# A change to a kernel

A Trainium2 kernel in raw Bass. Each change is traced through the code before it is run; then its result is given, and at the end why.

## The inputs

From the reference program:

~~~python
D_MODEL = 1024
BATCH = 1
SEQ = 256
DEPTH = 2
N_META = 16
BLK = 128
PAD = BLK - N_META
ROPE_THETA = 10000.0
EPS = 1e-6
NEG = -1e30
FOX_HEADS = 8
FOX_DH = 64
MLA_HEADS = 8
MLA_NOPE = 64
MLA_ROPE = 32
MLA_V = 64
MLA_QLORA = 384
MLA_KVLORA = 256
SWA_HEADS = 8
SWA_KV_HEADS = 2
SWA_DH = 64
WINDOW = 128
BRANCH_W = 512
N_BRANCH = 3
SPLIT_SIZES = (
    FOX_HEADS * FOX_DH, FOX_HEADS * FOX_DH, FOX_HEADS * FOX_DH, FOX_HEADS, BRANCH_W,
    MLA_QLORA, MLA_KVLORA, MLA_ROPE, BRANCH_W,
    SWA_HEADS * SWA_DH, SWA_KV_HEADS * SWA_DH, SWA_KV_HEADS * SWA_DH, BRANCH_W,
    N_BRANCH * D_MODEL,
)
N_IN = sum(SPLIT_SIZES)
MIX_W = D_MODEL // 4
N_BRANCH_2 = 4
CHUNK = 64
ROPE_BASE = 10000.0
CONV_K = 4
RET_HEADS = 4
RET_DK = MIX_W // RET_HEADS
RET_DV = MIX_W // RET_HEADS
SSD_HEADS = 4
SSD_P = MIX_W // SSD_HEADS
SSD_N = 128
SSD_GROUPS = 2
SSD_CONV_CH = MIX_W + 2 * SSD_GROUPS * SSD_N
GLA_HEADS = 4
GLA_DK = MIX_W // (2 * GLA_HEADS)
GLA_DV = MIX_W // GLA_HEADS
def setup_inputs(seed=0):
    out = dict(first_inputs(seed))
    for name, value in second_inputs(seed + 1).items():
        if name != "x":
            out[name + "_2"] = value
    return out
def setup_inputs(seed=0):
    import zlib
    import numpy as np
    out = dict(_drawn_inputs(seed))
    spreads = {}
    factors = {'norm_g': 3.106,
     'g_cq': 8.0,
     'g_ckv': 6.299,
     'sinks': 5.607,
     'ret_norm_g_2': 20.437,
     'ssd_conv_b_2': 3.099,
     'ssd_norm_g_2': 11.948,
     'gla_b_alpha_2': 3.5,
     'gla_norm_g_2': 21.0,
     'ml_conv_b_2': 7.532,
     'ml_b_i_2': 64.0,
     'ml_norm_g_2': 22.315,
     'final_norm_g_2': 7.742,
     'ffn_norm_g_2': 6.651}
    for name, (base, spread) in spreads.items():
        noise = np.random.default_rng([zlib.crc32(name.encode()), seed]).standard_normal(out[name].shape)
        drawn = base * np.exp(spread * noise) if base else spread * noise
        out[name] = jnp.asarray(drawn.astype(out[name].dtype))
    for name, factor in factors.items():
        out[name] = (out[name] * factor).astype(out[name].dtype)
    return out
~~~

## The kernel

This version passes the check below. Parts that the changes do not touch are left out, as marked.

~~~python
from contextlib import ExitStack
import numpy as np
import concourse.bass as bass
from concourse import mybir
F32 = mybir.dt.float32
F32R = mybir.dt.float32r
U32 = mybir.dt.uint32
ALU = mybir.AluOpType
ACT = mybir.ActivationFunctionType
AX = mybir.AxisListType
P = 128
D = 1024
KT = D // P
DEPTH = 2
META = 16
# ... lines 16 to 40 left out
def constants():
    f = np.float32
    cols, parts = {}, []
    def put(name, a):
        full = np.zeros((P, a.shape[1]), f)
        full[:a.shape[0]] = a
        at = sum(x.shape[1] for x in parts)
# ... lines 48 to 77 left out
    first = sum(x.shape[1] for x in parts)
# ... lines 79 to 86 left out
    put("first", np.tile(np.arange(8, 0, -1, dtype=f), (P, 1)))
# ... lines 88 to 93 left out
def build(nc, a, consts, out, events):
    ccols, _, c_shared, c_first = constants()
    with ExitStack() as ctx:
# ... lines 97 to 113 left out
        mem_high = ctx.enter_context(nc.sbuf_tensor("mem_high", [P, limit - n_low], F32))
# ... lines 115 to 121 left out
        def carve(*shape):
            n = int(np.prod(shape))
            top[0] += n
            first = top[0] - n
# ... lines 126 to 151 left out
        sq = carve(KT, TA)
        rstd = carve(2, TA)
        eps = carve(4)
        cs = carve(c_shared)
        par = carve(80)
        tsc = carve(4, TA)
        asc = carve(4, TA)
# ... lines 159 to 187 left out
        T = SEQ
        c_all = sum(n for _, n in ccols.values())
        gates2, gates2_r = carve_both(32, T)
# ... lines 191 to 217 left out
        sum2 = carve(8, T)
# ... lines 219 to 284 left out
        banks = [ctx.enter_context(nc.psum_tensor(f"bank{i}", [P, 512], F32)) for i in range(8)]
        ACC = banks[0:2]
        SB = banks[2:4]
        TB = banks[4:6]
        XB = banks[6]
# ... lines 290 to 297 left out
        def sig(name, *key, by=1):
            s = family(name)
            counts[name] += by
            new[(name, *key)] = counts[name]
            value_of[0] = s, counts[name]
            return s, by
        def at(name, *key):
            return family(name), events.get((name, *key), 1)
        w_loaded = [family(f"w_loaded{i}") for i in range(NSLOT)]
        block = ctx.enter_context(nc.Block())
        unit = {}
# ... lines 309 to 312 left out
        tiles = []
# ... lines 314 to 319 left out
        def full(eng, *name):
            n = unit[name]
            eng.wait_ge(*at(f"acc_full{n % 2}", *name))
            return ACC[n % 2]
        def free(*name):
            n = unit[name]
            s = family(f"acc_free{n % 2}")
            value_of[0] = s, n // 2 + 1
            return s, 1
        def evacuated(*name):
            n = unit[name]
            return family(f"acc_free{n % 2}"), n // 2 + 1
# ... lines 332 to 409 left out
        rope_no = {name: i for i, (name, _) in enumerate(R)}
# ... lines 411 to 413 left out
        NORM_SETS = (((0, 1), (2,)), ((3, 4), (5, 6)))
        NORMED = ((0, 1), (2, 3))
        GATED = ((0, 1), (1, 0), (1, 1))
        ORDER2 = (0, 1, 3, 2)
        def scores2(pe, l, i):
# ... lines 419 to 427 left out
            for c, j0, i0 in ((0, 0, 0), (256, P, P)):
                ins = pe.matmul(SB[g % 2][:, c:c + T - i0], k_[:, j0:j0 + P], q_[:, i0:T], start=True, stop=True)
            if m:
                row = (rowa, None, rowm)[m - 1]
                for c, i0 in ((0, 0), (256, P)):
                    ins = pe.matmul(TB[g % 2][:, c:c + T - i0], const("sel", 4)[:, hd * P:(hd + 1) * P],
                                    row[0:4, i0:T], start=True, stop=True)
            ins.then_inc(*sig("s2_full", g))
# ... lines 436 to 441 stand in the diff
            m, pair = ORDER2[i // 4], i % 4 // 2
            g, own = 8 * l + i // 2, pair_bank(i // 2)
            for hd in (i, i + 1):
                if m != 2:
                    pe.wait_ge(*at("a_ready", 12 * l + hd))
            if g >= 1:
                pe.wait_ge(*at("o2_read", g - (2 if own is XB else 1)))
            for bank in (own, XB)[:1 + (m == 3)]:
                if bank is own or m == 3:
                    for t, c, i0 in ((0, 0, 0), (1, 256, P)):
                        for p in range(2):
                            hd = 2 * pair + p
                            w = agla[:, hd, :] if m == 2 else aw[(i + p) % 4]
                            v = vtok[:, m, t, 64 * hd:64 * hd + 64] if bank is own else const("ones")[:, 0:64]
                            ins = pe.matmul(bank[64 * p:64 * p + 64, i0:T], v, w[:, c:c + T - i0],
# ... lines 457 to 461 left out
        def levels2(pe, l, n):
# ... lines 463 to 467 left out
            for t in range(2 if n < 8 else 1):
                for hd in range(4):
                    k_, q_ = lk[n % 2][32 * hd:32 * hd + 32, :], lq[n % 2][32 * hd:32 * hd + 32, :]
                    q0 = t * P if n < 8 else P
                    ins = pe.matmul((*SB, *TB)[hd][:, t * P:(t + 1) * P], k_[:, t * P:(t + 1) * P], q_[:, q0:q0 + P],
                                    start=True, stop=True)
            ins.then_inc(*sig("level_full", l, n))
        YB = [*SB, *TB]
        UB = [(XB, OB), (ACC[0], ACC[1])]
        STEPS = [(2 * c, 2) for c in range(10)] + [(20, 1), (21, 1)]
        def up_parts(F, m):
            c, (f0, nf) = next((c, s_) for c, s_ in enumerate(STEPS) if s_[0] <= F < s_[0] + s_[1])
# ... lines 480 to 484 left out
        def down_parts(F):
            c, f = next((c, F - f0) for c, (f0, nf) in enumerate(STEPS) if f0 <= F < f0 + nf)
            return c, *(v[c % 3][:, 4096 + f * D:4096 + (f + 1) * D] for v in (mring, mring_r))
        def mlp(pe, l, total):
            def down(c):
                f0, nf = STEPS[c]
                for F in range(f0, f0 + nf):
# ... lines 492 to 495 left out
                    for j in range(KT):
                        for i, (w_, a_) in enumerate(((high, a_h), (low, a_h), (high, a_l))):
# ... lines 498 to 501 left out
            for c, (f0, nf) in enumerate(STEPS):
                for f in range(nf):
# ... lines 504 to 509 left out
                    if F == 1:
                        pe.wait_ge(*evacuated("wo2", l, KT - 2))
                        pe.wait_ge(*evacuated("wo2", l, KT - 1))
# ... lines 513 to 519 left out
                    for m, k, i in order:
                        if F == 0 and (m, k, i) == (0, 0, 1):
                            total(TB[1], ("ffn", l), sq[:, 0, :], T)
# ... lines 523 to 535 left out
        def transposes(pe, g):
# ... lines 537 to 541 left out
            p, bank, side = sm[g % 2], TB[g % 2], XB[0:META, 2 * P * (g % 2):2 * P * (g % 2 + 1)]
            for q0, nq in TT:
                if not q0 and c:
                    continue
                ins = pe.transpose(bank[0:min(P, q0 + nq), q0:q0 + nq], p[0:nq, c:c + min(P, q0 + nq)],
# ... lines 547 to 549 left out
                if q0 > META:
                    ins = pe.transpose(bank[:, TA:TA + P], p[:, c + P:c + 2 * P], const("ident"))
# ... lines 552 to 597 left out
        def moe_pe(pe, logit, open_group):
# ... lines 599 to 614 left out
            bank = open_group(("place",))
# ... lines 616 to 618 left out
            ins.then_inc(*sig(f"acc_full{unit['place',] % 2}", "place"))
            pe.wait_ge(*evacuated("place"))
# ... lines 621 to 757 left out
        def moe_act(act):
            A, cp = nc.scalar.activation, nc.scalar.copy
            act.wait_ge(*at("token_sums", 0))
            A(token_root, XB[:, 0:2], ACT.Sqrt, bias=eps[:, 0:1], scale=1.0 / D).then_inc(*sig("token_root", 0))
# ... lines 762 to 786 left out
            def y_high(p, e):
                for j in range(2):
# ... lines 789 to 792 left out
                    cp(ye_h[0:CAP, 512 * j:512 * j + 512], SB[j][0:CAP, :]).then_inc(family("m_y_high"), 1)
# ... lines 794 to 833 left out
        def moe_dve(dve, st):
            V = nc.vector
            S3, TS, TTn = V.scalar_tensor_tensor, V.tensor_scalar, V.tensor_tensor
# ... lines 837 to 868 left out
            def tokens_low(c):
                for t in range(2):
                    part = slice(512 * c, 512 * c + 512)
# ... lines 872 to 913 left out
            def y_low(p, e):
                for j in range(2):
                    part = slice(512 * j, 512 * j + 512)
                    dve.wait_ge(family("m_y_high"), p * 2 * EXPERTS + 2 * e + j + 1)
                    TTn(ye_l[0:CAP, part], SB[j][0:CAP, :], ye_f[0:CAP, part], ALU.subtract).then_inc(family("m_y_low"), 1)
# ... lines 919 to 976 left out
        def _(pe):
            def open_group(name):
                n = unit[name] = len(unit)
                if n >= 2:
                    old = next(k for k, v in unit.items() if v == n - 2)
                    pe.wait_ge(*evacuated(*old))
                return ACC[n % 2]
# ... lines 984 to 991 left out
            def gemm(name, mms, out, chunk=None):
                bank = open_group(name)
                for i, (lhsT, rhs) in enumerate(mms):
                    ins = pe.matmul(out(bank), lhsT, rhs, start=(i == 0), stop=(i == len(mms) - 1))
                ins.then_inc(*sig(f"acc_full{unit[name] % 2}", *name))
# ... lines 997 to 1006 left out
            def split_pieces(src, kt, c, cuts):
                n, first = len(chunks), len(tiles)
# ... lines 1009 to 1014 left out
            def gemm3(name, ch, c0, m, operands, out, slots=tuple(range(KT)), key=None, src=(hh, hl), half=None):
                n, first, high, low = ch
                tile = max(i for i in range(first, len(tiles)) if tiles[i][1] < c0 + m)
                if tile > seen[0]:
                    pe.wait_ge(*at("w_split", tile))
                    seen[0] = tile
                bank = ACC[unit[name] % 2] if half else open_group(name)
# ... lines 1022 to 1041 left out
            def gemm3_two(names, ch, cols, m, lo, n, key, src=(hh, hl), between=None):
                first, high, low = ch[1:]
                tile = max(i for i in range(first, len(tiles)) if tiles[i][1] < cols[1] + m)
                two = [open_group(name) for name in names]
                kinds = ((high, src[0], "h_high"), (low, src[0], None), (high, src[1], "h_ready"))
                for part in ((0, 1), (2,)):
                    if part == (2,) and between:
                        between()
                    for name, bank, c0 in zip(names, two, cols):
# ... lines 1051 to 1061 left out
                        if part == (2,):
                            ins.then_inc(*sig(f"acc_full{unit[name] % 2}", *name))
# ... lines 1064 to 1070 left out
            def total(bank, key, acc, n):
                pe.wait_ge(*at("squares_added", key, bank is OB))
                pe.matmul(bank[:, 0:n], const("ones"), acc[:, 0:n], start=True, stop=True)\
                    .then_inc(*sig("sum_full", bank is OB, key))
# ... lines 1075 to 1081 left out
            for j in range(KT):
                bank = open_group(("xt", j))
# ... lines 1084 to 1086 left out
                ins.then_inc(*sig(f"acc_full{j % 2}", "xt", j))
            def rope2(name):
                pe.wait_ge(*evacuated(*name))
                gemm(("rot", *name), [(const("rot64"), asc[:, rope_tile(name), 0:T])], lambda b: b[:, 0:T])
            for l in range(DEPTH):
# ... lines 1092 to 1123 left out
                for j in range(4):
# ... lines 1125 to 1127 left out
                    if j == 1:
                        if l == 0:
                            pe.wait_ge(*at("tables1"))
                        pe.wait_ge(*evacuated("kr", l))
                        gemm(("krr", l), [(const("rot32", 32)[:, 0:32], asc[0:32, 3, :])], lambda b: b[0:32, 0:TA])
                        pe.wait_ge(*evacuated("cq", l, 4))
# ... lines 1134 to 1138 left out
                def rope_group(name, m, mat, lo=m0):
                    pe.wait_ge(*evacuated(*name))
# ... lines 1141 to 1170 left out
                for t, (t0, nt) in enumerate(KEYS):
                    gemm3(("mv", l, t), ch, 512, 512, lambda w_, h_: (h_[:, t0:t0 + nt], w_), lambda b: b[0:nt, 0:512],
                          slots=(3, 4), src=low_rank[1:])
                pe.wait_ge(*evacuated("mv", l, 2))
# ... lines 1175 to 1177 left out
                for i in range(24):
# ... lines 1179 to 1185 left out
                    for t0, nt in TT[m0 > 0:]:
                        ins = pe.matmul(SB[g % 2][0:nt, c:c + t0 + nt], q[0:K, hd, t0:t0 + nt],
# ... lines 1188 to 1211 left out
                phase_end.append(len(tiles))
# ... lines 1213 to 1218 left out
            for l in range(DEPTH):
                def totals():
                    total(XB, ("mix", l), tsc[:, 0, :] if l == 0 else sq[:, 0, :], T)
                    if l == 0:
                        total(OB, ("mix", l), sq[:, 0, :], T)
# ... lines 1224 to 1251 left out
                for j in range(6):
# ... lines 1253 to 1255 left out
                    if j == 0:
                        pe.wait_ge(*evacuated("ga", l))
# ... lines 1258 to 1279 left out
                bank = open_group(("rt", l))
                for t in range(2):
                    ins = pe.transpose(bank[:, 68 * t:68 * t + 68], rows[0:68, t * P:(t + 1) * P], const("ident", 68)[:, 0:68])
                ins.then_inc(*sig(f"acc_full{unit['rt', l] % 2}", "rt", l))
                pe.wait_ge(*at("conv_ready", l, 1))
                for t in range(2):
                    bank = open_group(("sxt", l, t))
                    for j in range(2):
                        ins = pe.transpose(bank[:, j * P:(j + 1) * P], conv[:, j, t * P:(t + 1) * P], const("ident"))
# ... lines 1289 to 1304 stand in the diff
                    scores2(pe, l, i)
                    gate_units(1)
                    if i == 11:
                        norm_sums(0)
                    if i >= 2 and i % 2 == 0:
                        pv2(pe, l, i - 2)
# ... lines 1311 to 1320 left out
                for n in range(4):
                    for j in range(KT):
# ... lines 1323 to 1326 left out
                        gemm3(("br2", l, n, j // 2), ch, j % 4 * P, P, lambda w_, h_: (w_, h_[:, 0:T]),
# ... lines 1328 to 1331 left out
                for j in range(KT):
                    if j % 2 == 0:
                        ch = split_chunk(a["w_out_2"], l, j * P, (j + 2) * P)
                    feat3(("wo2", l, j), ch, j % 2 * P, P, T, key=None if j else ("merged2", l))
# ... lines 1336 to 1339 left out
                phase_end.append(len(tiles))
# ... lines 1341 to 1346 left out
                else:
                    moe_pe(pe, logit, open_group)
        @block.sync
        def _(sp):
# ... lines 1351 to 1356 left out
            def mlp_step(c):
# ... lines 1358 to 1361 left out
                for m, w in enumerate((a["ffn_w1_2"], a["ffn_w3_2"])):
# ... lines 1363 to 1375 left out
            for n in range(mid):
# ... lines 1377 to 1382 left out
                if n >= params2_from[0]:
                    for dst, src in later[:6]:
                        sp.dma_start(dst, src, allow_slow_non_contiguous=True)\
# ... lines 1386 to 1403 left out
                    .then_inc(*sig("out_stored", by=16))
                sp.wait_ge(*at("dve_scaled", i))
                for n in range(3 * i, 3 * i + 3):
                    sp.wait_ge(family(f"m_raw{n}"), passes_done * (16 * TILES // RAW) + 16)
                sp.dma_start(by_bank(out[0, P:2 * P, :])[:, i], by_bank(ytok[:, 1, :])[:, i]).then_inc(*sig("out_stored", by=16))
            sp.wait_ge(*at("out_stored"))
# ... lines 1410 to 1415 stand in the diff
            pl.settle()
            for i, n in ((2, 384), (3, 256)):
                pl(pool.memset(eps[:, i:i + 1], EPS * n / D))
                pl.settle()
            pl(pool.memset(stat[:, :, :], 0.0))
            pl.settle()
            pl(pool.memset(qf[64:65, :, :], 1.0), sig("memory_set"))
            for l in range(DEPTH):
# ... lines 1424 to 1427 left out
                pl.settle()
                pl(pool.tensor_copy(km[64:96, 1:8, :], km[64:96, 0:1, :].broadcast_to((32, 7, TA))),
                   sig("kr_spread", l))
            pool.wait_ge(*at("pt_act", 24 * DEPTH - 1))
            pool.wait_ge(*at("o_full", 12 * DEPTH - 1))
            pool.dma_start(cs2, consts[:, c_first:c_all]).then_inc(*sig("tables2", by=16))
            for v in (agla, xbc[:, :, 0:3], mqk[:, :, 0:3]):
                pl.settle()
                pl(pool.memset(v, 0.0))
                pl.settle()
# ... lines 1438 to 1448 stand in the diff
            st = Steps(act, "act_own")
            for i, (dst, src) in enumerate(param_dmas[:n1]):
                act.dma_start(dst, src, allow_slow_non_contiguous=True).then_inc(*sig("params" if i else "norm_gains", i, by=16))
            act.dma_start(cs1, consts[:, c_shared:c_first]).then_inc(*sig("tables1", by=16))
            high_no = [0]
            def freed_by(i):
                s_, _, _ = tiles[i]
                if s_ < NHIGH:
                    return -1
                (_, *form, first), (_, *form_old, old), after = splits[s_], splits[s_ - NHIGH], splits[s_ - NHIGH + 1][3]
                return min(old + i - first, after - 1) if form_old == form else after - 1
            def high_parts(until, done=None):
                while high_no[0] < until and (done is None or freed_by(high_no[0]) <= done):
                    i = high_no[0]
                    high_no[0] += 1
                    s_, c0, c1 = tiles[i]
                    n, kt, c, first = splits[s_]
                    if i == first:
# ... lines 1467 to 1478 left out
            def follow(*name):
                full(act, *name)
# ... lines 1481 to 1485 left out
            def root_table():
                st(A(stat[0:1, 1, 14:15], eps[0:1, 0:1], ACT.Sqrt))
            def raw_tile(key, raw, gain, src, k, n):
                st(A(raw[1][:, k, 0:n], src[:, k, 0:n], ACT.Identity, scale=pc(gain, k)), sig("h_high", key, k))
            def square(key, src, k, n):
                st(A(sq[:, k, 0:n], src[:, k, 0:n], ACT.Square), sig("squares", key, k))
# ... lines 1492 to 1497 left out
            def root_of_sum(bank, key, slot, n, least=0):
                act.wait_ge(*at("sum_full", bank is OB, key))
                st(A(rstd[:, slot, 0:n], bank[:, 0:n], ACT.Sqrt, bias=eps[:, least:least + 1], scale=1.0 / D),
                   sig("root_done", slot, key))
            def root(name, slot, dim, n=TA, least=0, lo=0):
                b = full(act, *name)
                st(A(rstd[:, slot, lo:n], b[:, lo:n], ACT.Sqrt, bias=eps[:, least:least + 1], scale=1.0 / dim), free(*name))
            for l in range(DEPTH):
                if l == 0:
                    root_table()
                    act.wait_ge(*at("norm_gains", 0))
                    for k in range(KT):
                        act.wait_ge(*evacuated("xt", k))
# ... lines 1511 to 1516 left out
                else:
                    for k in range(KT):
                        full(act, "wo", l - 1, k)
                        if k < KT - 1:
                            follow("wo", l - 1, k)
                        act.wait_ge(*evacuated("wo", l - 1, k))
# ... lines 1523 to 1525 left out
                def high_some(tiles):
                    for k in tiles:
# ... lines 1528 to 1531 left out
                for j in range(5):
                    b = full(act, "cq", l, j)
                    lo = m0 if j < 3 else 0
                    st(cp(cqkv[:, j, lo:], b[:, lo:TA]))
                    st(A(qw[:, j, lo:], b[:, lo:TA], ACT.Square), free("cq", l, j))
# ... lines 1537 to 1544 left out
                def z_tile(j):
                    b = full(act, "z", l, j)
                    st(A(zs[:, j, m0:], b[:, m0:TA], ACT.Tanh, scale=0.5), sig("z_tanh", l, j))
                    ahead("z", l, j)
                for nm, dst, lo in (("fq", qf, m0), ("fk", kf, 0)):
                    for j in range(4):
                        b = full(act, nm, l, j)
                        st(cp(dst[0:64, 2 * j, lo:], b[0:64, lo:TA]))
                        st(cp(dst[0:64, 2 * j + 1, lo:], b[64:128, lo:TA]), free(nm, l, j))
                        ahead(nm, l, j)
                        if nm == "fk" and j == 1:
                            st.settle()
                            st(A(asc[0:8, 2, :], asc[0:8, 1, :], ACT.Ln, bias=1.0), sig("logf_ln", l))
                    if nm == "fq":
                        act.wait_ge(*evacuated("ff", l))
                        st(A(asc[0:8, 0, :], tsc[0:8, 3, :], ACT.Abs))
                        z_tile(0)
                        st.settle()
                        st(A(asc[0:8, 1, :], asc[0:8, 0, :], ACT.Exp, scale=-1.0))
                for c in range(2):
                    for t, (t0, nt) in enumerate(KEYS):
                        b = full(act, "fv", l, t, c)
                        st(cp(vf[0:nt, t, 256 * c:256 * c + 256], b[0:nt, 0:256]), free("fv", l, t, c))
# ... lines 1568 to 1614 left out
                for i in range(24):
# ... lines 1616 to 1623 left out
                    for t, (t0, nt) in list(enumerate(TT))[m0 > 0:]:
                        n = t0 + nt
                        st(A(sm[g % 2][0:nt, c:c + n], sm[g % 2][0:nt, c:c + n], ACT.Exp, scale=sc,
                             bias=s_[0:nt, 3 + t:4 + t], accum_out=s_[0:nt, 6 + t:7 + t]),
# ... lines 1628 to 1634 left out
                def high_branch(n):
                    act.wait_ge(*at("y_ready", 12 * l + 4 * n + 3))
                    for k, slot in enumerate(branch_slots(n)):
                        high_tile(("branch", l, n), k, zs[:, 4 * n + k, :], slot, TA, m0)
                def high_merged(j):
                    act.wait_ge(*at("merged", l, j))
                    high_tile(("merged", l), j, sq[:, j, :], merged_slot(j), TA, m0)
# ... lines 1642 to 1653 left out
            def raw_mix(l):
# ... lines 1655 to 1663 left out
                for k in range(KT):
                    full(act, "wo", DEPTH - 1, k)
                    if k < KT - 1:
                        follow("wo", DEPTH - 1, k)
                    act.wait_ge(*evacuated("wo", DEPTH - 1, k))
                    raw_and_square(("mix_raw", l), raw2, "final_mix_g", x2, k, T)
                follow("wo", DEPTH - 1, KT - 1)
            def gate2(l, j):
                b = full(act, "gz", l, j)
                st(A(zs2[:, j, :], b[:, 0:T], ACT.Tanh, scale=0.5), free("gz", l, j) if j >= 6 else sig("gz_tanh", l, j))
                ahead("gz", l, j)
            def copy_unit(dst, name, part, scale=1.0):
                b = full(act, *name)
                st(A(dst, b[part, 0:dst.shape[-1]], ACT.Copy, scale=scale), free(*name))
                ahead(*name)
            for l in range(DEPTH):
# ... lines 1680 to 1683 left out
                def high_some(tiles):
                    for k in tiles:
                        act.wait_ge(*at("h_raw", ("mix", l), k))
                        cp(hh[:, k, 0:T], h[:, k, 0:T]).then_inc(*sig("h_high", ("mix", l), k))
                for j, name in enumerate((nm, l, i) for nm in ("rq", "rk") for i in range(2)):
                    copy_unit(asc[:, rope_tile(name), 0:T], name, slice(0, P))
# ... lines 1690 to 1696 left out
                copy_unit(gla_q, ("gq", l), slice(0, P), scale=32 ** -0.5)
                copy_unit(gla_k, ("gk", l), slice(0, P))
                st(A(stat[0:1, 1, 14:15], eps[0:1, 0:1], ACT.Tanh))
# ... lines 1700 to 1709 left out
                def conv_tanh(j):
# ... lines 1711 to 1713 left out
                    st(A(asc[:, 2 + j % 2, 0:T], conv[:, j, :], ACT.Tanh, scale=0.5), sig("conv_tanh", l, j))
# ... lines 1715 to 1720 left out
                act.wait_ge(*evacuated("sdt", l))
                act.wait_ge(*evacuated("al", l))
                for src, dst, n in ((tsc[0:36, 0, 0:T], 0, 36), (lg, 1, P)):
                    st(A(asc[0:n, dst, 0:T], src, ACT.Abs))
                    st.settle()
                    st(A(asc[0:n, dst, 0:T], asc[0:n, dst, 0:T], ACT.Exp, scale=-1.0))
                st(A(stat[0:4, 1, 15:16], pc(f"a_log{l}", parts=4), ACT.Exp))
                st.settle()
                for dst, n in ((0, 36), (1, P)):
                    st(A(asc[0:n, dst, 0:T], asc[0:n, dst, 0:T], ACT.Ln, bias=1.0), sig("ln2", l, dst))
# ... lines 1731 to 1742 left out
                def gate_tanh(n):
                    for _ in range(n):
                        i = gn[0]
                        gn[0] += 1
                        b = full(act, "g2", l, i)
                        st(A(gates2[:, i, :], b[:, 0:T], ACT.Tanh, scale=0.5), free("g2", l, i))
# ... lines 1749 to 1751 left out
                st(A(rowe[0:4, :], rowb[32:36, :], ACT.Exp, scale=-1.0), sig("rowe_ready", l))
                def weight_sums(pair):
                    act.wait_ge(*at("o2_full", 8 * l + pair))
                    st(A(tsc[:, 2 + pair % 2, 0:T], XB[:, 0:T], ACT.Abs), sig("weight_sums", 8 * l + pair))
                def norm_roots(part):
                    act.wait_ge(*at("o2_done", l, part))
# ... lines 1758 to 1768 stand in the diff
                        st(A(v, v, ACT.Exp, scale=-0.5), sig("roots_ready", l, part) if some is NORM_SETS[part][-1] else None)
                for i in range(12):
                    g = 12 * l + i
                    if i >= 4:
                        act.wait_ge(*at("seg_arg", g))
# ... lines 1774 to 1779 left out
                def high_normed(part):
                    for n in NORMED[part]:
# ... lines 1782 to 1811 left out
                def up_high(F, m):
                    if F >= NHIGH:
                        act.wait_ge(*at("up1", F - NHIGH))
                    else:
                        old = splits_before_ffn[0] + F - NHIGH
                        act.wait_ge(*at(*last_use[splits[old][0]]))
                    if F < NSLOT:
                        act.wait_ge(*at(*last_use[chunks_before_ffn[0] + F - NSLOT]))
                    c, raw, _, high, _ = up_parts(F, m)
# ... lines 1821 to 1827 stand in the diff
                        if n == 0 and j == 2:
                            roots_of(1)
                        follow("br2", l, n, j)
                        if (n, j // 2) in GATED:
                            gate_tanh(1)
                        if n == 1 and j == 0:
# ... lines 1834 to 1839 left out
                for k in range(KT):
                    full(act, "wo2", l, k)
                    if l or k < KT - 1:
                        follow("wo2", l, k)
                    act.wait_ge(*evacuated("wo2", l, k))
                    if l:
                        c = pcol2["ffn_g1"][0] + k
                        st(A(gained(k), x2[:, k, :], ACT.Identity, scale=par2[:, c:c + 1]), sig("gained", k))
# ... lines 1848 to 1852 left out
                if l == 0:
# ... lines 1854 to 1861 left out
                    for F in range(NF):
                        act.wait_ge(*at("up_scaled", F))
                        st(A(tanh3[F % 2], hid[F % 2], ACT.Tanh, scale=0.5), sig("up_tanh", F))
# ... lines 1865 to 1874 left out
            st(A(token_root, token_sum, ACT.Sqrt, bias=eps[:, 0:1], scale=1.0 / D), sig("token_root", 1))
            act.wait_ge(*at("token_scale", 1))
            for c in range(2):
                part = ytok[:, 0, 512 * c:512 * c + 512]
                st(A(part, part, ACT.Identity, scale=token_scale[:, 0:1]), sig("act_scaled", c))
        @block.vector
        def _(dve):
            V = nc.vector
            st = Steps(dve, "dve_own")
# ... lines 1884 to 1891 left out
            def add_square(key, k, n, done=None):
                dve.wait_ge(*at("squares", key, k))
                if k:
                    st.settle()
                    st(V.tensor_tensor(sq[:, 0, 0:n], sq[:, 0, 0:n], sq[:, k, 0:n], ALU.add),
                       sig("squares_added", done or key, False) if k == KT - 1 else None)
            def add_weighted(k):
                dve.wait_ge(*at("squares", ("mix_raw", 0), k))
                w = pc("final_w", k)
                if k == 0:
                    st(V.tensor_scalar(tsc[:, 0, 0:T], sq[:, 0, 0:T], w, None, ALU.mult))
                    return
                st.settle()
                st(V.scalar_tensor_tensor(out=tsc[:, 0, 0:T], in0=sq[:, k, 0:T], scalar=w, in1=tsc[:, 0, 0:T], op0=ALU.mult,
                                          op1=ALU.add), sig("squares_added", ("mix", 0), False) if k == KT - 1 else None)
                st(V.tensor_tensor(sq[:, 0, 0:T], sq[:, 0, 0:T], sq[:, k, 0:T], ALU.add),
                   sig("squares_added", ("mix", 0), True) if k == KT - 1 else None)
            for j in range(KT):
                b = full(dve, "xt", j)
                st(V.tensor_copy(x[:, j, :], b[:, 0:TA]), free("xt", j))
            dve.wait_ge(*at("norm_gains", 0))
            def normalise(root, slot, gcol, src, dst, tiles, done, n=TA, d0=0, lo=0, then=None):
# ... lines 1914 to 1917 left out
                for i, k in enumerate(tiles):
                    st(V.scalar_tensor_tensor(out=dst[:, k, lo:n - d0], in0=src[:, k, d0 + lo:n], scalar=pc(gcol, i),
                                              in1=rstd[:, slot, d0 + lo:n], op0=ALU.mult, op1=ALU.mult),
                       done(i) if done else None)
                if then:
                    for k in tiles:
# ... lines 1924 to 1931 left out
            def low_until(until):
                while low_no[0] < until:
                    i = low_no[0]
                    low_no[0] += 1
                    s_, c0, c1 = tiles[i]
# ... lines 1937 to 1940 left out
                    st(V.tensor_tensor(low, raw, high, ALU.subtract), sig("w_split", i))
# ... lines 1942 to 1969 left out
            for l in range(DEPTH):
# ... lines 1971 to 2132 left out
                for n in range(3):
                    for j in range(KT):
                        b = ready("br", l, n, j)
                        if n == 0 and j == 0:
                            dve.wait_ge(*evacuated("g", l, 23))
                        st.settle()
                        dst = sq[:, j, m0:] if n == 0 else tsc[:, j % 4, m0:]
# ... lines 2140 to 2169 left out
            S3, TS, TTn = V.scalar_tensor_tensor, V.tensor_scalar, V.tensor_tensor
# ... lines 2171 to 2197 left out
            def conv_sum(l, j):
                src, nm, jj = (xbc[:, j, :], "ssd", j) if j < 6 else (mqk[:, j - 6, :], "ml", j - 6)
                dve.wait_ge(*(evacuated("xbc", l, j) if j < 6 else evacuated("mqk", l, jj)))
# ... lines 2201 to 2212 left out
            def pair_done(l, pair):
                m, p = ORDER2[pair // 2], pair % 2
                dve.wait_ge(*at("o2_full", 8 * l + pair))
                dst = o2[:, 2 * m + p, :]
# ... lines 2217 to 2219 left out
                elif m == 1:
# ... lines 2221 to 2223 left out
                    st(S3(out=dst, in0=tsc[:, 2, 0:T], scalar=0.5, in1=zs2[:, 2 + p, :], op0=ALU.mult, op1=ALU.mult),
                       done())
                else:
# ... lines 2227 to 2232 left out
                    st(TTn(dst, v, OB[:, 0:T], ALU.mult), done())
            for l in range(DEPTH):
# ... lines 2235 to 2249 left out
                for i, nm in enumerate(("cos64", "sin64")):
                    st(TTn(turned[:, i, :], const(nm)[:, 0:T], rstd[:, 0, 0:T], ALU.mult))
                dve.wait_ge(*evacuated("gq", l))
                st(TTn(gla_q, gla_q, rstd[:, 0, 0:T], ALU.mult))
                low_with("gq", l)
                dve.wait_ge(*evacuated("gk", l))
# ... lines 2256 to 2273 left out
                st(TS(tsc[32:36, 1, 0:T], b[0:4, 0:T], pc(f"b_i{l}", parts=4), None, ALU.add), free("mi", l))
                b = ready("mf", l)
                st(TS(tsc[32:36, 0, 0:T], b[0:4, 0:T], pc(f"b_f2{l}", parts=4), None, ALU.add), free("mf", l))
                low_with("mf", l)
                for j in range(6):
                    conv_sum(l, j)
                    low_with("xbc", l, j)
                    if j == 0:
                        b = ready("al", l)
                        st(TS(lg, b[:, 0:T], pc(f"b_alpha{l}"), None, ALU.add), free("al", l))
# ... lines 2284 to 2286 left out
                st(TS(tsc[0:4, 0, 0:T], b[0:4, 0:T], pc(f"dt_bias{l}", parts=4), None, ALU.add), free("sdt", l))
# ... lines 2288 to 2296 left out
                st(TTn(rows[64:68, :], rowb[0:4, :], asc[0:4, 0, 0:T], ALU.add))
                st(TTn(tsc[32:36, 2, 0:T], rowb[32:36, :], asc[32:36, 0, 0:T], ALU.subtract))
                st(TTn(lx[1], lx[0], asc[:, 1, 0:T], ALU.subtract))
# ... lines 2300 to 2332 left out
                st(V.tensor_copy(cols2[:, :, :], b[:, 0:136].rearrange("p (t c) -> p t c", t=2)), free("rt", l))
                st.settle()
                for t in range(2):
                    b = ready("sxt", l, t)
                    st(S3(out=vtok[:, 1, t, :].rearrange("p (h c) -> p h c", h=4),
                          in0=b[:, 0:256].rearrange("p (h c) -> p h c", h=4), scalar=0.5,
                          in1=cols2[:, t, 64:68].unsqueeze(2).broadcast_to((P, 4, 64)), op0=ALU.mult, op1=ALU.mult),
                       free("sxt", l, t))
                dve.wait_ge(*at("rowe_ready", l))
# ... lines 2342 to 2350 stand in the diff
                            k = 2 if m == 1 else k0 + p
                            dst = zs2[:, j, :] if m == 1 else tsc[:, 2 * (part ^ 1) + p, 0:T]
                            st.settle()
                            st(S3(out=dst, in0=o2[:, j, :], scalar=pc(f"{nm}_g{l}", p), in1=root_places(k, 1)[:, 0, :], op0=ALU.mult,
                                  op1=ALU.mult), sig("y2_ready", l, m) if m == 1 and p else None)
                            if m != 1:
                                st.settle()
                                st(S3(out=zs2[:, j, :], in0=zs2[:, j, :], scalar=1.0 if m == 3 else 0.0, in1=dst,
                                      op0=ALU.add, op1=ALU.mult), sig("y2_ready", l, m) if p else None)
                def low_normed(part):
                    for m in NORMED[part]:
# ... lines 2362 to 2365 left out
                for i in range(12):
# ... lines 2367 to 2370 left out
                    if m == 0:
                        for c, n in ((0, T), (256, P)):
                            st(S3(out=w[:, c:c + n], in0=SB[g % 2][:, c:c + n], scalar=64 ** -0.5,
                                  in1=const("decay")[:, hd * T:hd * T + n], op0=ALU.mult, op1=ALU.mult),
                               sig("a_ready", g) if c else None)
                    else:
                        col = 0 if m == 1 else 32
                        for t, (c, n) in enumerate(((0, T), (256, P))):
                            st(S3(out=seg[g % 2][:, c:c + n], in0=TB[g % 2][:, c:c + n],
# ... lines 2380 to 2382 left out
                        st(S3(out=w[:, :], in0=SB[g % 2][:, 0:W2B], scalar=0.25 if m == 1 else 0.25 * 64 ** -0.5,
                              in1=seg[g % 2][:, :], op0=ALU.mult, op1=ALU.mult), sig("a_ready", g))
                    if l == 0 and i >= 4:
# ... lines 2386 to 2390 left out
                        st(S3(out=x2[:, k, :], in0=x2[:, k, :], scalar=pc("final_g", k), in1=rstd[:, 1, 0:T],
# ... lines 2392 to 2418 left out
                def pick(n):
                    dve.wait_ge(*at("level_full", l, n))
                    last = 3 if n < 8 else 1
                    for hd in range(last + 1):
                        b = (*SB, *TB)[hd]
# ... lines 2424 to 2433 left out
                for n in range(9):
# ... lines 2435 to 2443 left out
                    if n == 1:
                        normed(0)
# ... lines 2446 to 2450 left out
                def low_merged2(j):
                    low_tile(("merged2", l), j, sq[:, j, 0:T], j, T)
                st.settle()
                for n in range(4):
                    for j in range(KT // 2):
                        b = ready("br2", l, n, j)
                        if j == 0:
# ... lines 2458 to 2480 stand in the diff
                for j in range(KT):
                    b = ready("wo2", l, j)
                    st(S3(out=x2[:, j, :], in0=b[:, 0:T], scalar=0.5, in1=x2[:, j, :], op0=ALU.mult, op1=ALU.add),
                       free("wo2", l, j))
                    low_after("wo2", l, j)
# ... lines 2486 to 2496 left out
                if l == 0:
# ... lines 2498 to 2503 left out
                    for F in range(NF):
# ... lines 2505 to 2509 left out
                        st(S3(out=hid[2 + F % 2], in0=u3, scalar=0.5, in1=rstd[:, 0, 0:T], op0=ALU.mult, op1=ALU.mult),
# ... lines 2511 to 2513 left out
                        st(S3(out=act3[F % 2], in0=tanh3[F % 2], scalar=1.0, in1=hid[F % 2], op0=ALU.add, op1=ALU.mult))
# ... lines 2515 to 2534 left out
            for q in range(2):
                st(S3(out=by_bank(ytok[:, 1, :])[:, q], in0=YB[2 + q][:, :].rearrange("p (a c) -> p a c", a=2),
# ... lines 2537 to 2539 left out
def kernel(**inputs):
# ... lines 2541 to 2546 left out
    for m, w in enumerate((w1, w3)):
# ... lines 2548 to 2563 left out
~~~

## The check

Each version is built for the chip and then run in the instruction-level simulator with its race detector on. The run must end, and the outputs must be finite and agree with the reference within bounds. A version can fail by a data race, a semaphore race, a deadlock, NaN or inf, wrong values, a read of memory that it has not written, or a refusal by the build. The simulator fills memory that was never written with NaN and refuses most reads of bytes that still belong to an earlier tile. The race detector takes semaphore waits and drains, with what follows from them, as order. Queue order serves between TensorE's matmuls and transposes, except in the row-tile case below; on another engine it does not order a compute instruction's write after an earlier compute instruction's read, whatever the distance. It also counts as data races, when nothing orders them, two engines on one PSUM bank and 32-partition quadrant, reads included; two matmuls from different row tiles of one tiling mode into one bank and quadrant; and two Pool instructions in which different Q7 cores both read or both write the same 16 partitions, the cores being counted from each operand's start partition. A wait on an engine's compute instruction covers its earlier compute instructions. Most reads of SBUF or PSUM bytes last written under another tensor's name are refused, padding included.

## Change 1, to the kernel above

~~~diff
--- before.py
+++ after.py
@@ -436,6 +436,8 @@
         def root_places(i, n):
             tiles, first = (tsc, i) if i < 2 else (asc, 3) if i == 2 else (asc, i - 3)
             return tiles[:, first:first + n, 0:T]
+        def pair_buffer(q):
+            return (tsc, asc)[q // 2 % 2][:, 2 * (q % 2):2 * (q % 2) + 2, 0:T]
         def pair_bank(pair):
             return XB if pair == 7 else OB
         def pv2(pe, l, i):
@@ -1289,16 +1291,16 @@
                     ins.then_inc(*sig(f"acc_full{unit['sxt', l, t] % 2}", "sxt", l, t))
                 def norm_sums(part):
                     pe.wait_ge(*at("o_squares", l, part))
-                    for some in NORM_SETS[part]:
+                    for i0, some in enumerate(NORM_SETS[part]):
                         name = "ssm", l, some[0]
-                        bank = open_group(name)
+                        bank = SB[i0] if part else open_group(name)
                         for h_, i in enumerate(some):
                             mat, feature_tiles = NORMS[i]
                             for t in feature_tiles:
                                 ins = pe.matmul(bank[:, h_ * T:(h_ + 1) * T], const(mat), squ[:, t, :],
                                                 start=(not h_ and t == feature_tiles[0]), stop=(t == feature_tiles[-1]),
                                                 skip_group_check=True)
-                        ins.then_inc(*sig(f"acc_full{unit[name] % 2}", *name))
+                        ins.then_inc(*(sig("late_sums", *name) if part else sig(f"acc_full{unit[name] % 2}", *name)))
                 for i in range(12):
                     if i in (4, 8):
                         pe.wait_ge(*at("conv_ready", l, 5 if i == 4 else 9))
@@ -1410,6 +1412,15 @@
         @block.gpsimd
         def _(pool):
             pl = Steps(pool, "pool_own")
+            def pairs_added(l):
+                for q in range(11):
+                    n, j = q // 4 + 1, q % 4
+                    v = sq[:, 2 * j:2 * j + 2, 0:T]
+                    pool.wait_ge(*evacuated("br2", l, n, j))
+                    if n > 1:
+                        pool.wait_ge(*at("pair_added", l, q - 4))
+                    pl(pool.tensor_tensor(v, v if n > 1 else sum2[:, 2 * j:2 * j + 2, :], pair_buffer(q), ALU.add),
+                       sig("pair_added", l, q))
             pl(pool.memset(eps[:, 0:1], EPS))
             pl.settle()
             pl(pool.memset(eps[:, 1:2], EPS * EPS))
@@ -1438,11 +1449,13 @@
             pool.wait_ge(*at("merged", DEPTH - 1, KT - 1))
             pl.settle()
             pl(pool.memset(rows, 0.0), sig("memory_set2", 0))
+            pairs_added(0)
             pool.wait_ge(*at("ffn_done"))
             pl.settle()
             for v in (agla, xbc[:, :, 0:3], mqk[:, :, 0:3], rows):
                 pl(pool.memset(v, 0.0), sig("memory_set2", 1) if v is rows else None)
                 pl.settle()
+            pairs_added(1)
         @block.scalar
         def _(act):
             A, cp = nc.scalar.activation, nc.scalar.copy
@@ -1758,11 +1771,13 @@
                     four = slice(4 * part, 4 * part + 4)
                     st(A(squ[:, four, :], o2[:, four, :], ACT.Square), sig("o_squares", l, part))
                 def roots_of(part):
-                    for some in NORM_SETS[part]:
+                    for i0, some in enumerate(NORM_SETS[part]):
                         i, n = some[0], len(some)
-                        b = full(act, "ssm", l, i)
+                        if part:
+                            act.wait_ge(*at("late_sums", "ssm", l, i))
+                        b = SB[i0] if part else full(act, "ssm", l, i)
                         st(A(root_places(i, n), b[:, 0:n * T].rearrange("p (a b) -> p a b", a=n), ACT.Ln,
-                             bias=eps[:, 0:1], scale=1.0 / (256 if i == 2 else 64)), free("ssm", l, i))
+                             bias=eps[:, 0:1], scale=1.0 / (256 if i == 2 else 64)), None if part else free("ssm", l, i))
                     st.settle()
                     for some in NORM_SETS[part]:
                         v = root_places(some[0], len(some))
@@ -1821,7 +1836,7 @@
                     act.wait_ge(*at(f"mlp_w13_{c % 3}", c))
                     st(cp(high, raw), sig("up_high", F, m))
                 def high_merged2(j):
-                    act.wait_ge(*at("merged2", l, j | 1))
+                    act.wait_ge(*(at("pair_added", l, 8 + j // 2) if j < 6 else at("merged2_last", l)))
                     high_tile(("merged2", l), j, sq[:, j, 0:T], j, T)
                 for n in range(4):
                     for j in range(KT // 2):
@@ -2342,9 +2357,9 @@
                 def normed_early(part):
                     st.settle()
                     st(V.tensor_copy(stat[0:1, 0, 14:15], stat[0:1, 0, 13:14]), sig("o2_done", l, part))
-                def normed(part):
+                def normed(part, some=None):
                     dve.wait_ge(*at("roots_ready", l, part))
-                    for m in NORMED[part]:
+                    for m in some or NORMED[part]:
                         nm, k0 = (("ret", 0), ("ssd", 2), ("gla", 3), ("ml", 5))[m]
                         for p in range(2):
                             j = 2 * m + p
@@ -2458,23 +2473,29 @@
                             dve.wait_ge(*evacuated("g2", l, 8 * n + 7))
                         st.settle()
                         two = slice(2 * j, 2 * j + 2)
-                        dst = tsc[:, 2 * (j % 2):2 * (j % 2) + 2, 0:T] if n else sum2[:, two, :]
-                        st(S3(out=dst, in0=gates2[:, n * 8 + 2 * j:n * 8 + 2 * j + 2, :], scalar=1.0,
+                        q = 4 * n + j - 4
+                        if q >= 4:
+                            dve.wait_ge(*at("pair_added", l, q - 4))
+                        st(S3(out=pair_buffer(q) if n else sum2[:, two, :],
+                              in0=gates2[:, n * 8 + 2 * j:n * 8 + 2 * j + 2, :], scalar=1.0,
                               in1=b[:, :].rearrange("p (j c) -> p j c", j=2), op0=ALU.add, op1=ALU.mult), free("br2", l, n, j))
-                        if n:
+                        if q == 11:
                             st.settle()
-                            st(TTn(sq[:, two, 0:T], sq[:, two, 0:T] if n > 1 else sum2[:, two, :], dst, ALU.add),
-                               sig("merged2", l, 2 * j + 1) if n == 3 else None)
+                            st(TTn(sq[:, two, 0:T], sq[:, two, 0:T], pair_buffer(q), ALU.add), sig("merged2_last", l))
                         low_after("br2", l, n, j)
                         if (n, j // 2) in GATED:
                             low_gates(1)
                         if n == 0 and j == 3:
-                            normed(1)
-                        if n == 1 and j == 1:
+                            normed(1, NORMED[1][:1])
+                        if n == 1 and j == 0:
+                            normed(1, NORMED[1][1:])
+                        if n == 1 and j == 2:
                             low_normed(1)
-                        if n == 3 and j:
-                            low_merged2(2 * j - 2)
-                            low_merged2(2 * j - 1)
+                        if n == 3 and j >= 2:
+                            low_merged2(2 * j - 4)
+                            low_merged2(2 * j - 3)
+                low_merged2(4)
+                low_merged2(5)
                 low_merged2(6)
                 low_merged2(7)
                 st(V.tensor_copy(stat[0:1, 0, 14:15], stat[0:1, 0, 13:14]), sig("mix_done", l))
~~~

### Trace

**1. Hunks in order.**
- `pair_buffer(q)`: q%4 = 0,1,2,3 gives tsc[0:2], tsc[2:4], asc[0:2], asc[2:4].
- `norm_sums(1)` leaves the ACC rotation for SB[0] and SB[1], and signals `late_sums`.
- Pool gains `pairs_added(l)`: eleven adds into sq, signalled by `pair_added`.
- `pairs_added(0)` follows the rows memset, and `pairs_added(1)` follows the memsets after `ffn_done`.
- `roots_of(1)` waits on `late_sums` and reads SB. It no longer frees an ACC unit.
- `high_merged2` waits on `pair_added` 8, 9, 10 for j<6, else on `merged2_last`.
- `normed` takes a subset of branches.
- The DVE merge loop writes pair buffers, waits on `pair_added` q-4 from q=4, and does only the q=11 add itself. `normed(1)` is split between (n=0, j=3) and (n=1, j=0). `low_normed(1)` moves to (1, 2), and the `low_merged2` calls move later.

**2. Operand legality on Pool.** `pl(pool.tensor_tensor(v, ..., pair_buffer(q), ALU.add)` has sq, sum2, tsc and asc as operands. `carve` gives sq, sum2, tsc and asc their places in an SBUF allocation. No PSUM operand appears. Every operand spans all partitions, so each Q7 core touches its own sixteen. For n=2, q=4, j=0, the add reads back sq[0:2] written at q=0. The line `pool.wait_ge(*at("pair_added", l, q - 4))` orders that.

**3. Does Pool see complete inputs?** At q=0 Pool waits `evacuated("br2", l, 1, 0)`. That count is raised by DVE's S3, which writes pair_buffer(0). A wait on an engine's compute instruction covers its earlier compute instructions, so the sum2[0:2] write from (n=0, j=0) is covered too. At q=5 the pair is (2, 1), and the same holds for tsc[2:4]. At q=10 it is (3, 2), with asc[0:2]. Pool's inputs are ready in each trip.

**4. Buffer reuse among the pairs.** q=4 writes tsc[0:2], which Pool read at q=0; DVE waits `pair_added` 0 first. q=8 waits on 4. q=11 waits on 7, which also covers Pool's sq[6:8] write at q=7 that DVE's final add reads. Thus `if q >= 4: dve.wait_ge(...)` closes reuse between pair writes. It says nothing about other writers of tsc and asc.

**5. Roots against pair buffers.** `root_places` for part 1: i=3 with n=2 gives asc[0:2], and i=5 with n=2 gives asc[2:4]. Branch m=2 reads k=3,4 and branch m=3 reads k=5,6. The pair writes into asc are q=2 at (1, 2) and q=3 at (1, 3). Both `normed` calls come earlier on DVE, and `st.settle()` stands in front of each S3 of the loop. DVE's root reads are therefore finished before asc is overwritten.

**6. What else does `normed` write?** Is its scratch still clear of the pairs after the split? For m != 1 the line is `dst = ... else tsc[:, 2 * (part ^ 1) + p, 0:T]`. With part=1, part ^ 1 = 0, so p=0 writes tsc[0] and p=1 writes tsc[1]. Those are exactly pair_buffer(0).

The call for m=2 at (n=0, j=3) precedes q=0 on DVE, and `st.settle()` follows before q=0's write. That part is sound.

The call for m=3 now runs at (n=1, j=0). In that trip q = 4*1+0-4 = 0, and DVE does this:
- S3 writes tsc[0:2] and increments acc_free through `free("br2", l, 1, 0)`.
- `low_after("br2", l, 1, 0)` runs, then possibly `low_gates(1)`; (1, 0) is in GATED.
- `normed(1, NORMED[1][1:])` waits `roots_ready`, settles, and S3 writes tsc[0]. It then settles again, updates zs2[6], and does the same with tsc[1].

After that same acc_free increment, Pool starts its q=0 add, which reads tsc[0:2].

**7. Is there an order between Pool's read and DVE's second write?** The needed chain runs from `pair_added` (l, 0) to DVE. DVE's first wait on it is under `if q >= 4`, at q=4, four trips later. `roots_ready` part 1 comes from ACT at (n=0, j=2), before the pair existed. `st.settle()` concerns DVE's own steps. ACT's printed waits on Pool's adds are in `high_merged2`, whose smallest is pair 8. PE's printed merge waits name no `pair_added`. The bodies of `low_after` and `low_gates` are left out. They are unchanged by the diff, while `pair_added` is a new name, so they cannot name it. Pool signals nothing else between `memory_set2` and this add. Nothing orders the pair.

**8. Effect.** Pool reads tsc[0:2] while DVE may overwrite it with normalised branch data. The Trainium skill's architecture page says that engines run in parallel and meet only through semaphores, so issue times cannot serve as order. If Pool is late, sq[0:2] would also be wrong. In any schedule the detector sees a read and a write on two engines with no ordering chain. Before the change the whole `normed(1)` ran at (0, 3) and the pair's reader was DVE itself, so the overlap was harmless.

**9. Late sums in SB.** PE writes SB[0] and SB[1] after `o_squares` part 1. ACT reads them after `late_sums`. `o2_done` follows DVE's preceding work in the queue, and `o_squares` follows `o2_done`. The exact call place of `norm_sums(1)` is left out, so its distance from `level_full` readers cannot be pinned. No fault is shown.

**10. Deadlock.** Pool's q=0 needs only DVE's first n=1 evacuation. DVE at q=4 needs Pool's q=0. ACT's `high_merged2` for 0..5 needs q=8..10, and for 6,7 needs DVE's final add, which does not wait on those high tiles; `low_merged2(0..3)` before it need q=8 and 9. The ACT placement of these calls is partly left out, but no cycle follows from the printed lines. `pairs_added(0)` stands before Pool's `ffn_done` wait, the right side for layer 0.

**11. Ranking.** The unordered overwrite of tsc[0:2] by `normed(1, NORMED[1][1:])` against Pool's q=0 add occurs in layer 0 already and depends on no schedule. Wrong values would be a possible consequence, met later. The forecast is a data race in SBUF.

Verdict before the run: it fails with a data race (chance of passing: 4 in 100).

### Result

The version failed with a data race.

~~~text
RaceCondition: Single-core race (core 0)
WRITE(mem_high) without proper synchronization with prior op READ(mem_high) which is Pool instruction #35, but this WRITE is only synchronized with Pool instructions through #33.
Prior Instruction I-19227 :  PL TensorTensor wait:S[acc_free0]>=163 out=[dt.float32@mem_high_set+2176:[[36367, 128], [272, 2], [1, 256]]] in=[dt.float32@mem_high_set+31030:[[36367, 128], [1, 512]], dt.float32@mem_high_set+5908:[[36367, 128], [272, 2], [1, 256]]] op=AluOpType.add  update:S[pair_added]++1
Current Instruction I-26971 : DVE TensorScalarPtr wait:S[w_split]>=235 out=[dt.float32@mem_high_set+5908:[[36367, 128], [1, 256]]] in=[dt.float32@mem_high_set+3808:[[36367, 128], [1, 256]], dt.float32@mem_high_set+23236:[[36367, 128], [1, 1]], dt.float32@mem_high_set+7540:[[36367, 128], [1, 256]]] op0=AluOpType.mult reverse0=False op1=AluOpType.mult reverse1=False apply_transpose=False is_tensor_scalar_addr=False is_scalar_tensor_tensor=True is_tensor_tensor_scan=False negate_second_output=False  update:S[dve_own]++1
~~~

## Trying a fix

Steps 6 and 7 found this fault: Pool instruction #35 is the q=0 add reading `tsc[0:2]` at 5908. The DVE write to 5908 takes its root from 7540, `asc[2]`, so it is `normed` for m=3, p=0. A repair needs scratch outside `pair_buffer(0)`; `tsc[2:4]` is idle until q=1.

~~~diff
--- before.py
+++ after.py
@@ -2365,5 +2365,5 @@
                             j = 2 * m + p
                             k = 2 if m == 1 else k0 + p
-                            dst = zs2[:, j, :] if m == 1 else tsc[:, 2 * (part ^ 1) + p, 0:T]
+                            dst = zs2[:, j, :] if m == 1 else tsc[:, 2 + p, 0:T]
                             st.settle()
                             st(S3(out=dst, in0=o2[:, j, :], scalar=pc(f"{nm}_g{l}", p), in1=root_places(k, 1)[:, 0, :], op0=ALU.mult,
~~~

Part 0 keeps its scratch, since 2 * (0 ^ 1) is 2. Part 1 moves to `tsc[2:4]`, which is `pair_buffer(1)`: DVE first fills it at (1, 1), after the settle, and Pool reads it only after that evacuation. Layer 1 follows layer 0's Pool reads through `pair_added`. No count or space changes. The remaining risk is a left-out reader of `tsc[2:4]`, or a second fault in the late sums or Pool adds hidden by this one. Chance of passing: 82 in 100.

The patched version passed the check.

The run confirms that scratch in `tsc[2:4]` closes the race, and it shows no second fault; the patched version was not run on a chip. It is a cure: the overwrite of the rows that Pool reads is gone, with no wait added and no part of the change given up. "`tsc[2:4]` is idle until q=1" rested partly on left-out lines; the run bears it out. So did "Layer 1 follows layer 0's Pool reads through `pair_added`": layer 0's last Pool read of these rows is at q=9, DVE's own waits end at `pair_added` 7, and the rest of the order runs through ACT's wait in `high_merged2` and lines left out. "A repair needs scratch outside `pair_buffer(0)`" is too strict: a DVE wait on `pair_added` 0 before the `normed` call at (1, 0) would order the overwrite too; that was not run.

## Why change 1 failed

The deciding rule, that engines meet only through semaphores, comes from the Trainium skill's architecture page. Before the change these lines were protected by DVE's own order: the scratch writes, the pair write and the add that read the pair were all DVE steps, with `st.settle()` between them. A chip has the same unordered overwrite and could spoil `sq[0:2]`; not run.

The trace in hindsight. Steps 6 and 7 decided it, and both the failing run and the patched version bear them out.

Step 10 is false in "`low_merged2(0..3)` before it need q=8 and 9". With `2 * j - 4`, the calls for 0 and 1 come at j=2 and need `pair_added` 8; those for 2 and 3 come at j=3, after the final add. The conclusion, no cycle, stands. Step 5 names only the first pair writes into `asc`, q=2 and q=3; q=6, 7, 10 and 11 write there too, later on DVE, so its conclusion also stands.

Step 7 inferred the left-out bodies of `low_after` and `low_gates` from the new name, and step 9 lacked the place of `norm_sums(1)`. The patched version keeps the late sums in `SB` and the waits examined in step 10, so the simulator finds no fault in either.

To carry over. When a consumer of a scratch buffer moves to another engine, list every writer of the buffer, not only the rotation's own, and see that each write is ordered before or after the consumer's read.
